# A change to a kernel

A Trainium2 kernel in Tile. Each change is traced through the code before it is run; then its result is given, and at the end why.

## The inputs

From the reference program:

~~~python
D_MODEL = 2048
BATCH = 1
SEQ = 256
DEPTH = 2
GRID_W = 64
A_HEAD_DIM = 128
A_WIDTH = D_MODEL // 2
A_HEADS = A_WIDTH // A_HEAD_DIM
HGRN_CHUNK = 64
B_WIDTH = D_MODEL // 2
B_GROUP_DIM = 128
B_GROUPS = B_WIDTH // B_GROUP_DIM
B_CHUNK = 128
IN0_COLS = 5 * A_WIDTH + 2 * B_WIDTH
MIX0_WIDTH = A_WIDTH + B_WIDTH
C_HEAD_DIM = 128
C_Q_HEADS = D_MODEL // C_HEAD_DIM
C_KV_HEADS = C_Q_HEADS // 4
C_GROUP = C_Q_HEADS // C_KV_HEADS
C_Q_BLOCK = 128
ROPE_THETA = 10000.0
IN1_COLS = (C_Q_HEADS + 2 * C_KV_HEADS) * C_HEAD_DIM
MIX1_WIDTH = C_Q_HEADS * C_HEAD_DIM
D_FF = 5632
CONV_W = 3
N_EVEN = (DEPTH + 1) // 2
N_ODD = DEPTH // 2
ALPHA = (2.0 * DEPTH) ** 0.25
BETA = (8.0 * DEPTH) ** -0.25
LN_EPS = 1e-5
RMS_EPS = 1e-6
kernel_name = 'hybrid_hgrn2_gmlp_axialgqa_convffn_deepnorm'
_drawn_inputs = setup_inputs
def setup_inputs(seed: int = 0) -> dict:
    key = jax.random.key(seed)
    ks = jax.random.split(key, 24)
    f32 = jnp.float32
    def nrm(k, shape, scale):
        return jax.random.normal(k, shape, f32) * scale
    return {
        'x': nrm(ks[0], (BATCH, SEQ, D_MODEL), 1.0),
        'w_in_ab': nrm(ks[1], (N_EVEN, D_MODEL, IN0_COLS), D_MODEL ** -0.5),
        'hgrn_lb_table': nrm(ks[2], (DEPTH + 1, A_WIDTH), 0.1),
        'hgrn_norm_g': 1.0 + nrm(ks[3], (N_EVEN, A_WIDTH), 0.02),
        'gmlp_ln_g': 1.0 + nrm(ks[4], (N_EVEN, B_WIDTH), 0.02),
        'gmlp_ln_b': nrm(ks[5], (N_EVEN, B_WIDTH), 0.02),
        'gmlp_ws': nrm(ks[6], (N_EVEN, B_GROUPS, B_CHUNK, B_CHUNK), B_CHUNK ** -0.5),
        'gmlp_bias': 1.0 + nrm(ks[7], (N_EVEN, B_GROUPS, B_CHUNK), 0.02),
        'w_out_ab': nrm(ks[8], (N_EVEN, MIX0_WIDTH, D_MODEL), BETA * MIX0_WIDTH ** -0.5),
        'w_in_attn': nrm(ks[9], (N_ODD, D_MODEL, IN1_COLS), D_MODEL ** -0.5),
        'q_norm_g': 1.0 + nrm(ks[10], (N_ODD, C_HEAD_DIM), 0.02),
        'k_norm_g': 1.0 + nrm(ks[11], (N_ODD, C_HEAD_DIM), 0.02),
        'w_out_attn': nrm(ks[12], (N_ODD, MIX1_WIDTH, D_MODEL), BETA * MIX1_WIDTH ** -0.5),
        'ffn_up': nrm(ks[13], (DEPTH, D_MODEL, 2 * D_FF), D_MODEL ** -0.5),
        'ffn_conv_w': nrm(ks[14], (DEPTH, CONV_W, 2 * D_FF), CONV_W ** -0.5),
        'ffn_conv_b': nrm(ks[15], (DEPTH, 2 * D_FF), 0.02),
        'ffn_down': nrm(ks[16], (DEPTH, D_FF, D_MODEL), BETA * D_FF ** -0.5),
        'ln1_g': 1.0 + nrm(ks[17], (DEPTH, D_MODEL), 0.02),
        'ln1_b': nrm(ks[18], (DEPTH, D_MODEL), 0.02),
        'ln2_g': 1.0 + nrm(ks[19], (DEPTH, D_MODEL), 0.02),
        'ln2_b': nrm(ks[20], (DEPTH, D_MODEL), 0.02),
    }
def setup_inputs(seed=0):
    import zlib
    import numpy as np
    out = dict(_drawn_inputs(seed))
    spreads = {}
    factors = {'hgrn_lb_table': 5.983,
     'hgrn_norm_g': 8.0,
     'gmlp_ln_g': 8.0,
     'gmlp_ln_b': 8.0,
     'gmlp_bias': 8.0,
     'q_norm_g': 8.0,
     'k_norm_g': 8.0,
     'ffn_conv_b': 6.744}
    for name, (base, spread) in spreads.items():
        noise = np.random.default_rng([zlib.crc32(name.encode()), seed]).standard_normal(out[name].shape)
        drawn = base * np.exp(spread * noise) if base else spread * noise
        out[name] = __import__('jax').numpy.asarray(drawn.astype(out[name].dtype))
    for name, factor in factors.items():
        out[name] = (out[name] * factor).astype(out[name].dtype)
    return out
~~~

## The kernel

This version passes the check below. Parts that the changes do not touch are left out, as marked.

~~~python
import math
from contextlib import ExitStack
import concourse.bass as bass
import concourse.tile as tile
from concourse import mybir
from concourse._compat import with_exitstack
F32 = mybir.dt.float32
F32R = mybir.dt.float32r
I32 = mybir.dt.int32
AF = mybir.ActivationFunctionType
ALU = mybir.AluOpType
AX = mybir.AxisListType
P = 128
T = 256
D = 2048
KT = D // P
DFF = 5632
NUP = DFF // 256
NH = 8
ALPHA = 4.0 ** 0.25
# ... lines 21 to 26 stand in the diff
def trunk_kernel(
    ctx: ExitStack,
    tc: tile.TileContext,
    x_tok: bass.AP,
    x_fm: bass.AP,
    w_in0: bass.AP,
    w_out0: bass.AP,
    w_in1: bass.AP,
    w_out1: bass.AP,
    w_up: bass.AP,
    w_down: bass.AP,
    conv: bass.AP,
    ln_rows: bass.AP,
    small: bass.AP,
    gm_rows: bass.AP,
    gm_bias: bass.AP,
    gm_ws: bass.AP,
    qk_rows: bass.AP,
    ident_d: bass.AP,
    masks_d: bass.AP,
    rope_d: bass.AP,
    out: bass.AP,
):
    nc = tc.nc
    PS = bass.MemoryType.PSUM
    cst = ctx.enter_context(tc.tile_pool(name="cst", bufs=1))
    wst = ctx.enter_context(tc.tile_pool(name="wst", bufs=4))
    whl = ctx.enter_context(tc.tile_pool(name="whl", bufs=4))
    tiny = ctx.enter_context(tc.tile_pool(name="tiny", bufs=2))
    psp = ctx.enter_context(tc.tile_pool(name="psp", bufs=8, space=PS))
    xh = cst.tile([P, KT, T], F32R, name="xh")
    xl = cst.tile([P, KT, T], F32R, name="xl")
    xt = cst.tile([P, 2, D], F32, name="xt")
    row_g = cst.tile([P, D], F32, name="row_g")
    row_b = cst.tile([P, D], F32, name="row_b")
    ident = cst.tile([P, P], F32, name="ident")
    stats = cst.tile([P, 2, 4, 6], F32, name="stats")
    ln_eps = cst.tile([P, 1], F32, name="ln_eps")
    rms_eps = cst.tile([P, 1], F32, name="rms_eps")
    cv = cst.tile([P, NUP, 2, 2, 4], F32, name="cv")
    def bank():
        return psp.tile([P, 512], F32, name="ps")
# ... lines 69 to 78 stand in the diff
    def mm3(o, ah, al, bh, bl, start, stop):
        nc.tensor.matmul(o, ah, bh, start=start, stop=False, skip_group_check=True)
        nc.tensor.matmul(o, ah, bl, start=False, stop=False, skip_group_check=True)
        nc.tensor.matmul(o, al, bh, start=False, stop=stop, skip_group_check=True)
# ... lines 83 to 94 stand in the diff
    def fm_block(w, act, nkb):
        ps = [bank(), bank()]
        for kb in range(nkb):
            h, l = wtile(w[kb])
            for j in range(2):
                k = 2 * kb + j
                ah, al = act(k)
                for c in range(4):
                    o = ps[c // 2][:, (c % 2) * T:(c % 2 + 1) * T]
# ... lines 104 to 135 stand in the diff
        shape = list(v.shape)
        t = tiny.tile(shape, F32, name="nt%d" % shape[-1])
        nc.scalar.activation(t, v, AF.Ln)
        nc.scalar.activation(r, t, AF.Exp, scale=-0.5)
        nc.vector.tensor_mul(t, r, r)
# ... lines 141 to 150 stand in the diff
        nb = tiny.tile([P, 1], F32, name="nb")
        nc.vector.bn_aggr(mv, stats[:, tt])
# ... lines 153 to 195 stand in the diff
            blocks = {}
            def evac(b, ps):
                c = ev.tile([P, 4, T], F32, name="c")
                for i in range(4):
                    h = ps[i // 2][:, (i % 2) * T:(i % 2 + 1) * T]
                    prm = cv[:, b, i // 2, i % 2]
                    nc.scalar.activation(c[:, i], h, AF.Identity, bias=prm[:, 3:4], scale=prm[:, 1:2])
                    nc.vector.scalar_tensor_tensor(c[:, i, 1:T], h[:, 0:T - 1], prm[:, 0:1], c[:, i, 1:T], ALU.mult, ALU.add)
                    nc.vector.scalar_tensor_tensor(c[:, i, 0:T - 1], h[:, 1:T], prm[:, 2:3], c[:, i, 0:T - 1], ALU.mult, ALU.add)
                nc.scalar.activation(c[:, 0:2], c[:, 0:2], AF.Silu)
                nc.gpsimd.tensor_mul(c[:, 0:2], c[:, 0:2], c[:, 2:4])
                ah = actp.tile([P, 2, T], F32R, name="ah")
                al = actp.tile([P, 2, T], F32R, name="al")
                split(ah, al, c[:, 0:2])
                blocks[b] = (ah, al)
# ... lines 211 to 229 stand in the diff
        mixp = st0.enter_context(tc.tile_pool(name="mixp", bufs=1))
        mh = mixp.tile([P, KT, T], F32R, name="mh")
        ml = mixp.tile([P, KT, T], F32R, name="ml")
        def m_act(k):
            return mh[:, k], ml[:, k]
        with ExitStack() as st1:
            gp = st1.enter_context(tc.tile_pool(name="gp", bufs=1))
            c0 = st1.enter_context(tc.tile_pool(name="c0", bufs=1))
            ones = c0.tile([P, P], F32, name="ones")
            msk = c0.tile([P, 2, P], I32, name="msk")
            sm0 = c0.tile([P, 2 * T], F32, name="sm0")
            sm1 = c0.tile([P, 2 * T], F32, name="sm1")
            cm = [sm0, sm1]
            sc0 = c0.tile([P, 2 * T], F32, name="sc0")
            sc1 = c0.tile([P, 2 * T], F32, name="sc1")
            sc = [sc0, sc1]
            smal = c0.tile([P, 32], F32, name="smal")
            lb = c0.tile([P, NH], F32, name="lb")
            oml = c0.tile([P, NH], F32, name="oml")
            gmw = c0.tile([P, NH, P], F32, name="gmw")
# ... lines 250 to 258 stand in the diff
                    nc.vector.memset(cm[d].rearrange("p (n c) -> p n c", c=64)[:, :, d * 63:d * 63 + 1], 0.0)
                    nc.vector.memset(sc[d], 0.0)
                tb = smal[:, 0:24].rearrange("p (j h) -> p j h", j=3)
                e3 = c0.tile([P, 3, NH], F32, name="e3")
                nc.vector.tensor_max(lb, tb[:, 0], tb[:, 1])
                nc.vector.tensor_max(lb, lb, tb[:, 2])
                for j in range(3):
                    nc.vector.tensor_sub(e3[:, j], tb[:, j], lb)
                nc.scalar.activation(e3, e3, AF.Exp)
                nc.vector.tensor_add(oml, e3[:, 0], e3[:, 1])
                nc.vector.tensor_add(oml, oml, e3[:, 2])
                nc.vector.reciprocal(oml, oml)
# ... lines 271 to 282 stand in the diff
                for tt in range(2):
                    nc.scalar.copy(t[:, tt], ps[tt])
                iv[c] = t
            def q_evac(p, ps):
                q = gp.tile([P, 512], F32, name="q", bufs=1)
                gs = gp.tile([P, 512], F32, name="gs", bufs=2)
                nc.scalar.copy(q, ps[0])
                nc.scalar.activation(gs, ps[1], AF.Sigmoid)
                for i in range(2):
                    cs = slice(i * T, i * T + T)
                    h = 2 * p + i
                    nc.vector.scalar_tensor_tensor(gs[:, cs], ps[1][:, cs], ng[:, h:h + 1], gs[:, cs], ALU.mult, ALU.mult)
                return q, gs
            def f_evac(p, ps, q):
                res = []
                for d in range(2):
# ... lines 299 to 304 stand in the diff
                    tcl = gp.tile([P, 512], F32, name="tcl", bufs=2)
                    td = gp.tile([P, 512], F32, name="td", bufs=2)
                    tk = gp.tile([P, 512], F32, name="tk", bufs=1)
                    dec = gp.tile([P, 8], F32, name="dec", bufs=4)
                    for i in range(2):
                        h = 2 * p + i
                        cs = slice(i * T, i * T + T)
                        nc.vector.tensor_scalar(ta[:, cs], ta[:, cs], oml[:, h:h + 1], lb[:, h:h + 1], ALU.mult, ALU.add)
                    nc.gpsimd.tensor_scalar(tk, ta, -1.0, 1.0, ALU.mult, ALU.add)
                    nc.scalar.activation(ta, ta, AF.Ln)
                    if d == 0:
                        nc.vector.tensor_tensor_scan(tb, cm[0], ta, 0.0, ALU.mult, ALU.add)
                    else:
                        def rev(a):
                            return bass.AP(a.tensor, a.offset + 511, [list(a.ap[0]), [-1, 512]])
                        nc.vector.tensor_tensor_scan(rev(tb[:, 0:512]), rev(cm[1][:, 0:512]), rev(ta[:, 0:512]), 0.0, ALU.mult, ALU.add)
# ... lines 321 to 323 left out
                    last = 63 if d == 0 else 0
                    b_mid = _ap(tb[:, mid:mid + 1], [64, 8], [0, 64])
                    b_last = _ap(tb[:, last:last + 1], [64, 8], [0, 64])
                    nc.vector.tensor_sub(v3(ta), v3(tb), b_mid)
                    nc.vector.tensor_sub(v3(tcl), v3(tb), b_last)
                    nc.scalar.activation(td, ta, AF.Exp)
                    nc.scalar.activation(ta, ta, AF.Exp, scale=-1.0)
                    nc.scalar.activation(tb, tb, AF.Exp)
                    nc.scalar.activation(tcl, tcl, AF.Exp, scale=-1.0)
                    nc.vector.tensor_copy(dec, v3(tb)[:, :, last])
                    nc.vector.tensor_mul(td, td, q)
                    nc.vector.tensor_mul(ta, ta, tk)
                    nc.gpsimd.tensor_mul(tcl, tcl, tk)
                    nc.gpsimd.tensor_mul(tb, tb, q)
                    res[d] = (td, ta, tb, tcl, dec)
                return res
# ... lines 340 to 345 stand in the diff
                    for i in range(2):
                        for tt in range(2):
                            cs = slice(i * T + tt * P, i * T + tt * P + P)
                            mm(ps[:, cs], ke[:, cs], qe[:, cs], start=(i == 0 and tt == 0), stop=True)
# ... lines 350 to 357 stand in the diff
                    for d in range(2):
                        for tt in range(2):
                            c = (2 * d + tt) * P
# ... lines 361 to 367 stand in the diff
                    for d, n in ((0, 0), (0, 2), (1, 2), (0, 1), (1, 3), (1, 1)):
                        r = slice((n % 2) * 64, (n % 2) * 64 + 64)
                        a = len([key for key in at if key[1] % 2 == n % 2])
                        o = pk[n % 2][:, a * P:a * P + P]
                        at[d, n] = o
                        mm(o, kd[r, 2 * d + n // 2], v[r, n // 2, hc[i]:hc[i] + P], start=(a == 0), stop=True)
                    for d in range(2):
                        order = (0, 1, 2) if d == 0 else (3, 2, 1)
                        nc.scalar.copy(S[:, d, 0], at[d, order[0]])
                        for a in (1, 2):
                            nn = i * 4 + order[a]
# ... lines 379 to 385 stand in the diff
                    for tt in range(2):
                        cs = slice(i * T + tt * P, i * T + tt * P + P)
                        for d in range(2):
                            mm(po[:, cs], v[:, tt, vs], sc[d][:, cs], start=(i == 0 and tt == 0 and d == 0), stop=False)
                    for d in range(2):
                        for a in range(3):
                            n = a + 1 if d == 0 else 2 - a
                            cs = slice(i * T + n * 64, i * T + n * 64 + 64)
                            mm(po[:, cs], states[i][:, d, a], res[d][2][:, cs], start=False, stop=(d == 1 and a == 2))
                yield
                sq = gp.tile([P, 512], F32, name="sq", bufs=1)
# ... lines 397 to 405 stand in the diff
                nc.vector.scalar_tensor_tensor(nw, pm, rms_eps, nw, ALU.add, ALU.mult)
                nc.vector.tensor_scalar(nw, nw, -0.5, 1.5, ALU.mult, ALU.add)
                nc.gpsimd.tensor_mul(r0, r0, gs)
                nc.vector.tensor_mul(sq, po, nw)
                nc.vector.tensor_mul(sq, sq, r0)
                split(mh[:, 2 * p:2 * p + 2], ml[:, 2 * p:2 * p + 2], sq.rearrange("p (h t) -> p h t", h=2))
            def v_evac(c, ps):
                v = row_b.rearrange("p (a c) -> p a c", a=2)
                for tt in range(2):
                    nc.scalar.copy(v[:, tt, c * 512:c * 512 + 512], ps[tt])
                    nc.vector.bn_stats(stats[:, tt, c], v[:, tt, c * 512:c * 512 + 512])
# ... lines 417 to 422 stand in the diff
                    rs = tiny.tile([P, 1], F32, name="rs")
                    nc.vector.bn_aggr(mv, stats[:, tt, 0:2])
                    nc.vector.tensor_scalar(ve, mv[:, 1:2], LN_EPS, None, ALU.add)
                    rstd_of(rs, ve)
                    for c in range(2):
                        cs = slice(c * 512, c * 512 + 512)
# ... lines 429 to 435 stand in the diff
                        g = 2 * a + i
                        for tt in range(2):
                            c = (2 * i + tt) * P
                            mm(ps[:, c:c + P], v[:, tt, g * P:g * P + P], gmw[:, g], start=(i == 0 and tt == 0), stop=True)
                    s = gp.tile([P, 512], F32, name="ta" if a < 2 else "tb", bufs=2)
                    nc.vector.tensor_add(s.rearrange("p (g a t) -> p g a t", g=2, a=2),
                                         ps.rearrange("p (g a t) -> p g a t", g=2, a=2),
                                         _ap(gmb[:, 2 * a, 0:1], [P, 2], [0, 2], [1, P]))
                    sts.append(s)
                    yield
            def u_evac(c, ps):
                for b in range(2):
                    s = sts[2 * c + b]
                    k = NH + 4 * c + 2 * b
                    nc.vector.tensor_mul(s, s, ps[b])
                    split(mh[:, k:k + 2], ml[:, k:k + 2], s.rearrange("p (h t) -> p h t", h=2))
            order = ["I0", "Q0", "F0", "Q1", "F1", "Q2", "I1", "F2", "Q3", "F3", "V0", "V1", "U0", "U1"]
# ... lines 453 to 464 stand in the diff
                    consts2()
                if kind == "I":
                    i_evac(i, ps)
                elif kind == "Q":
                    qg[i] = q_evac(i, ps)
                elif kind == "F":
                    side.append(hgrn(i, f_evac(i, ps, qg[i][0]), qg[i][1]))
                elif kind == "V":
                    v_evac(i, ps)
                    if i == 1:
                        side.append(gmlp())
                else:
# ... lines 477 to 484 stand in the diff
        ml1 = mixp.tile([P, KT, T], F32R, name="ml1")
        def m1_act(k):
            return mh1[:, k], ml1[:, k]
        with ExitStack() as st1:
            ap = st1.enter_context(tc.tile_pool(name="ap", bufs=1))
            rope = ap.tile([P, 2, 2, P], F32, name="rope")
            rq = ap.tile([P, 2, 2, P], F32, name="rq")
            rk = ap.tile([P, 2, 2, P], F32, name="rk")
            kh = ap.tile([P, 4, T], F32R, name="kh")
# ... lines 494 to 505 stand in the diff
                t2 = ap.tile([P, 4, P], F32, name="t2", bufs=1)
                ss = tiny.tile([P, 4], F32, name="ss")
                rs = tiny.tile([P, 4], F32, name="rs4")
                pv = ps.rearrange("p (h d) -> p h d", h=4)
                nc.scalar.copy(q, pv)
                nc.scalar.activation(t1, pv, AF.Square)
                nc.vector.tensor_reduce(ss, t1, AX.X, ALU.add)
                nc.vector.tensor_scalar(ss, ss, 1.0 / P, RMS_EPS, ALU.mult, ALU.add)
                rstd_of(rs, ss)
                nc.vector.tensor_mul(q, q, _ap(rs[:, 0:1], [1, 4], [0, P]))
                nc.vector.tensor_mul(t1, q, _ap(tab[:, tt, 0, 0:1], [0, 4], [1, P]))
                for a in range(2):
                    nc.gpsimd.tensor_mul(_ap(t2[:, 0, 32 * a:32 * a + 1], [P, 4], [64, 2], [1, 32]),
# ... lines 519 to 524 stand in the diff
                ts = slice(tt * P, tt * P + P)
                split(oh[:, :, ts], ol[:, :, ts], pt.rearrange("p (h t) -> p h t", h=4))
            def attention(c, ps):
# ... lines 528 to 538 stand in the diff
                        mm3(pp[:, tt * T:tt * T + T], qh[:, i, ts], ql[:, i, ts], kh[:, c], kl[:, c],
                            start=(tt == 0), stop=True)
                    mx = tiny.tile([P, 2], F32, name="mx")
                    sm = tiny.tile([P, 2], F32, name="sm")
                    nc.vector.tensor_reduce(mx, pp.rearrange("p (a s) -> p a s", a=2), AX.X, ALU.max)
                    nc.vector.tensor_scalar(mx, mx, -scale, None, ALU.mult)
                    pr = ap.tile([P, 2, T], F32, name="pr", bufs=2)
                    for tt in range(2):
                        nc.scalar.activation(pr[:, tt], pp[:, tt * T:tt * T + T], AF.Exp,
                                             bias=mx[:, tt:tt + 1], scale=scale, accum_out=sm[:, tt:tt + 1])
# ... lines 549 to 581 stand in the diff
    return np.ascontiguousarray(w.reshape(k // 256, 2, 128, n // 512, 512).transpose(3, 0, 2, 1, 4))
def _layout(np, i):
    g = {k: np.asarray(v) for k, v in i.items()}
    d = {}
    x = g["x"][0]
    d["x_tok"] = x.reshape(2, 128, 2048)
    d["x_fm"] = x.T.reshape(16, 128, 256).transpose(1, 0, 2)
# ... lines 589 to 591 left out
    for name in _ORDER0:
        kind, n = name[0], int(name[1])
        if kind in "IUV":
            o = off[kind.lower()] + 512 * n
            cols.append(w[:, o:o + 512])
        else:
            for part in ("q", "g") if kind == "Q" else ("fw", "bw"):
                o = off[part] + 256 * n
                cols.append(w[:, o:o + 256])
    d["w_in0"] = _blocks(np, np.concatenate(cols, axis=1))
    d["w_out0"] = _blocks(np, g["w_out_ab"][0])
    w = g["w_in_attn"][0]
    d["w_in1"] = _blocks(np, np.concatenate([w[:, 2048:2560], w[:, 2560:3072], w[:, :2048]], axis=1))
    d["w_out1"] = _blocks(np, g["w_out_attn"][0])
    d["w_up"] = np.stack([
        _blocks(np, u.reshape(2048, 2, 22, 256).transpose(0, 2, 1, 3).reshape(2048, 11264)) for u in g["ffn_up"]])
    d["w_down"] = np.stack([_blocks(np, u) for u in g["ffn_down"]])
    cw = np.concatenate([g["ffn_conv_w"], g["ffn_conv_b"][:, None]], axis=1)
    d["conv"] = cw.reshape(2, 4, 2, 22, 2, 128).transpose(0, 5, 3, 2, 4, 1)
    d["ln_rows"] = np.stack([g["ln1_g"], g["ln1_b"], g["ln2_g"], g["ln2_b"]], axis=1)
    d["small"] = np.concatenate([g["hgrn_lb_table"].reshape(24, 128), g["hgrn_norm_g"].reshape(8, 128)], axis=0).T
    d["gm_rows"] = np.concatenate([g["gmlp_ln_g"], g["gmlp_ln_b"]], axis=0)
    d["gm_bias"] = g["gmlp_bias"].reshape(1, 1024)
    d["gm_ws"] = g["gmlp_ws"][0].transpose(2, 0, 1)
# ... lines 616 to 618 left out
    d["qk_rows"] = np.concatenate([qg, swap(qg), kg, swap(kg)])[None]
    d["ident"] = np.eye(128, dtype=np.float32)
# ... lines 621 to 629 left out
    d["rope"] = np.stack([cos, sin], axis=1).reshape(2, 128, 2, 128).transpose(1, 0, 2, 3).astype(np.float32)
    return {k: np.ascontiguousarray(v) for k, v in d.items()}
_INS = ["x_tok", "x_fm", "w_in0", "w_out0", "w_in1", "w_out1", "w_up", "w_down", "conv", "ln_rows", "small",
        "gm_rows", "gm_bias", "gm_ws", "qk_rows", "ident", "masks", "rope"]
def _build(data):
    import concourse.bacc as _bacc
    nc = _bacc.Bacc("TRN2", target_bir_lowering=False, num_devices=1)
    arrays, args = {}, []
    for name in _INS:
        a = data[name]
# ... lines 640 to 646 stand in the diff
    import numpy as _np
    from concourse.bass_utils import run_bass_kernel_spmd as _run
    nc, arrays = _build(_layout(_np, inputs))
    r = _run(nc, [arrays], core_ids=[0])
    return r.results[0]["out_0_dram"].reshape(1, 256, 2048)
~~~

## The check

Each version is built for the chip and then run in the instruction-level simulator with its race detector on. The run must end, and the outputs must be finite and agree with the reference within bounds. A version can fail by a data race, a semaphore race, a deadlock, NaN or inf, wrong values, a read of memory that it has not written, or a refusal by the build. The simulator fills memory that was never written with NaN and refuses most reads of bytes that still belong to an earlier tile. Tile gives a tile its slot at its first write; tiles of one tag take their slots in the order in which the code first writes them, while other ready work may be reordered; a deadlock over slots is found when the kernel is built.

## Change 1, to the kernel above

~~~diff
--- before.py
+++ after.py
@@ -21,6 +21,7 @@
 LN_EPS = 1e-5
 RMS_EPS = 1e-6
 ACT_BUFS = 12
+HOLD = 4
 def _ap(ap, *dims):
     return bass.AP(ap.tensor, ap.offset, [list(ap.ap[0])] + [list(d) for d in dims])
 @with_exitstack
@@ -69,10 +70,10 @@
     def split(h, l, src):
         nc.scalar.copy(h, src)
         nc.vector.tensor_sub(l, src, h.bitcast(F32))
-    def wtile(src):
+    def wtile(src, pool=None):
         s = wst.tile([P, 2, 512], F32, name="s")
-        h = whl.tile([P, 2, 512], F32R, name="h")
-        l = whl.tile([P, 2, 512], F32R, name="l")
+        h = (pool or whl).tile([P, 2, 512], F32R, name="h")
+        l = (pool or whl).tile([P, 2, 512], F32R, name="l")
         nc.sync.dma_start(s, src)
         split(h, l, s)
         return h, l
@@ -83,12 +84,16 @@
     def mm(o, a, b, start, stop):
         nc.tensor.matmul(o, a, b, start=start, stop=stop, skip_group_check=True)
     side = []
+    nxt_id = [0]
     def tick():
         if side:
             try:
                 next(side[0])
             except StopIteration:
                 side.pop(0)
+    def wait(n):
+        for _ in range(n):
+            yield
     def flush():
         while side:
             tick()
@@ -104,32 +109,27 @@
                     cs = slice(c * P, c * P + P)
                     mm3(o, h[:, j, cs], l[:, j, cs], ah, al,
                         start=(k == 0 and c % 2 == 0), stop=(k == 2 * nkb - 1))
-            tick()
+                tick()
         return ps
-    def tm_block(w, act, kbs, hold=0, done=None):
-        ps = [bank(), bank()]
-        n = len(kbs)
-        def part(i, hl, tt):
+    class TmBlock:
+        def __init__(self, w, act, kbs):
+            self.w, self.act, self.kbs, self.ps = w, act, kbs, [bank(), bank()]
+        def part(self, i, hl, tt):
+            n, ts = len(self.kbs), slice(tt * P, tt * P + P)
             for j in range(2):
-                ah, al = act(2 * kbs[i] + j)
-                ts = slice(tt * P, tt * P + P)
-                mm3(ps[tt], ah[:, ts], al[:, ts], hl[0][:, j], hl[1][:, j],
+                ah, al = self.act(2 * self.kbs[i] + j)
+                mm3(self.ps[tt], ah[:, ts], al[:, ts], hl[0][:, j], hl[1][:, j],
                     start=(i == 0 and j == 0), stop=(i == n - 1 and j == 1))
-        for i in range(n - hold):
-            hl = wtile(w[kbs[i]])
-            part(i, hl, 0)
-            part(i, hl, 1)
-            tick()
-        if hold:
-            hls = [wtile(w[kbs[i]]) for i in range(n - hold, n)]
-            for tt in range(2):
-                for i, hl in zip(range(n - hold, n), hls):
-                    part(i, hl, tt)
-                done(ps[tt], tt)
-        elif done is not None:
-            done(ps[0], 0)
-            done(ps[1], 1)
-        return ps
+        def both(self, lo, hi):
+            for i in range(lo, hi):
+                hl = wtile(self.w[self.kbs[i]])
+                self.part(i, hl, 0)
+                tick()
+                self.part(i, hl, 1)
+                tick()
+            return self
+    def tm_block(w, act, kbs):
+        return TmBlock(w, act, kbs).both(0, len(kbs)).ps
     def x_act(k):
         return xh[:, k], xl[:, k]
     def rstd_of(r, v):
@@ -141,10 +141,12 @@
         nc.vector.tensor_mul(t, t, v)
         nc.vector.tensor_scalar(t, t, -0.5, 1.5, ALU.mult, ALU.add)
         nc.vector.tensor_mul(r, r, t)
+    def load(dst, src):
+        tc.keep_in_program_order(nc.sync.dma_start(dst, src))
     def load_rows(layer, which):
         for dst, i in ((row_g, 2 * which), (row_b, 2 * which + 1)):
-            nc.sync.dma_start(dst, ln_rows[layer, i].partition_broadcast(P))
-    def ln_half(tt, final):
+            load(dst, ln_rows[layer, i].partition_broadcast(P))
+    def ln_stat(tt):
         mv = tiny.tile([P, 2], F32, name="mv")
         ve = tiny.tile([P, 1], F32, name="ve")
         rs = tiny.tile([P, 1], F32, name="rs")
@@ -153,43 +155,95 @@
         nc.vector.tensor_scalar(ve, mv[:, 1:2], LN_EPS, None, ALU.add)
         rstd_of(rs, ve)
         nc.vector.scalar_tensor_tensor(nb, mv[:, 0:1], -1.0, rs, ALU.mult, ALU.mult)
-        for q in range(4):
-            cs = slice(q * 512, q * 512 + 512)
-            z = xt[:, tt, cs]
-            if q % 2 == 0:
-                nc.vector.scalar_tensor_tensor(z, z, mv[:, 0:1], row_g[:, cs], ALU.subtract, ALU.mult)
-                nc.vector.scalar_tensor_tensor(z, z, rs, row_b[:, cs], ALU.mult, ALU.add)
-            else:
-                nc.scalar.activation(z, z, AF.Identity, bias=nb, scale=rs)
-                nc.gpsimd.tensor_mul(z, z, row_g[:, cs])
-                nc.gpsimd.tensor_add(z, z, row_b[:, cs])
-            if final:
-                nc.sync.dma_start(out[tt, :, cs], z)
-                continue
-            pt = bank()
-            for i in range(4):
-                nc.tensor.transpose(pt[:, i * P:i * P + P], xt[:, tt, q * 512 + i * P:q * 512 + i * P + P], ident)
-            ts = slice(tt * P, tt * P + P)
-            pv = pt.rearrange("p (k t) -> p k t", k=4)
-            split(xh[:, 4 * q:4 * q + 4, ts], xl[:, 4 * q:4 * q + 4, ts], pv)
-    def resid(n, last, scaled=True, final=False):
-        def done(ps, tt):
-            z = xt[:, tt, n * 512:n * 512 + 512]
-            if scaled:
-                nc.vector.scalar_tensor_tensor(z, z, ALPHA, ps, ALU.mult, ALU.add)
-            else:
-                nc.vector.tensor_add(z, z, ps)
-            if last:
-                nc.vector.bn_stats(stats[:, tt, n], z)
-                if n == 3:
-                    ln_half(tt, final)
-        return done
-    def out_proj(w, act, korder, layer):
-        for n in range(4):
-            tm_block(w[n], act, korder, hold=4 if n == 3 else 0, done=resid(n, True))
-    def ffn(layer, final):
+        return mv, rs, nb
+    def ln_norm(tt, q, st, on_dve, final):
+        mv, rs, nb = st
+        cs = slice(q * 512, q * 512 + 512)
+        z = xt[:, tt, cs]
+        if on_dve:
+            nc.vector.scalar_tensor_tensor(z, z, mv[:, 0:1], row_g[:, cs], ALU.subtract, ALU.mult)
+            nc.vector.scalar_tensor_tensor(z, z, rs, row_b[:, cs], ALU.mult, ALU.add)
+        else:
+            nc.scalar.activation(z, z, AF.Identity, bias=nb, scale=rs)
+            nc.gpsimd.tensor_mul(z, z, row_g[:, cs])
+            nc.gpsimd.tensor_add(z, z, row_b[:, cs])
+        if final:
+            nc.sync.dma_start(out[tt, :, cs], z)
+    def ln_turn(tt, q):
+        pt = bank()
+        for i in range(4):
+            c = q * 512 + i * P
+            nc.tensor.transpose(pt[:, i * P:i * P + P], xt[:, tt, c:c + P], ident)
+        ts = slice(tt * P, tt * P + P)
+        split(xh[:, 4 * q:4 * q + 4, ts], xl[:, 4 * q:4 * q + 4, ts], pt.rearrange("p (k t) -> p k t", k=4))
+    def resid(ps, tt, n, last, scaled):
+        z = xt[:, tt, n * 512:n * 512 + 512]
+        if scaled:
+            nc.vector.scalar_tensor_tensor(z, z, ALPHA, ps, ALU.mult, ALU.add)
+        else:
+            nc.vector.tensor_add(z, z, ps)
+        if last:
+            nc.vector.bn_stats(stats[:, tt, n], z)
+    def ln_tables():
+        tc.keep_in_program_order(nc.scalar.preload_act_table_set("natural_log_exp_and_others"))
+    def boundary(w, act, kbs, n, scaled, nxt):
+        final = nxt is None
+        E = mybir.EngineType
+        with tc.tile_pool(name="hold%d" % nxt_id[0], bufs=HOLD) as hold:
+            nxt_id[0] += 1
+            blk = TmBlock(w, act, kbs)
+            m = len(kbs) - HOLD
+            blk.both(0, m)
+            ln_tables()
+            with tc.manual_schedule(engines={E.PE, E.DVE, E.Activation, E.Pool}):
+                hls = [wtile(w[kbs[m + i]], hold) for i in range(HOLD)]
+                for i in range(HOLD):
+                    blk.part(m + i, hls[i], 0)
+                if not final:
+                    nb = TmBlock(nxt, x_act, list(range(KT // 2)))
+                    nls = [wtile(nxt[i]) for i in range(HOLD)]
+                resid(blk.ps[0], 0, n, True, scaled)
+                st = ln_stat(0)
+                for q in (0, 1, 2, 3):
+                    ln_norm(0, q, st, q in (0, 3), final)
+                for i in range(HOLD):
+                    blk.part(m + i, hls[i], 1)
+                if not final:
+                    ln_turn(0, 0)
+                    nb.part(0, nls[0], 0)
+                    nb.part(1, nls[1], 0)
+                    ln_turn(0, 1)
+                resid(blk.ps[1], 1, n, True, scaled)
+                st = ln_stat(1)
+                for q in (0, 1, 2, 3):
+                    ln_norm(1, q, st, q in (0, 3), final)
+                if final:
+                    return None
+                nb.part(2, nls[2], 0)
+                nb.part(3, nls[3], 0)
+                ln_turn(1, 0)
+                nb.part(0, nls[0], 1)
+                nb.part(1, nls[1], 1)
+                ln_turn(1, 1)
+                nls += [wtile(nxt[i], hold) for i in (4, 5)]
+                nb.part(2, nls[2], 1)
+                for q in (2, 3):
+                    ln_turn(0, q)
+                    ln_turn(1, q)
+                nb.part(3, nls[3], 1)
+                for i in range(HOLD, KT // 2):
+                    hl = nls[i] if i < 6 else wtile(nxt[i], hold)
+                    nb.part(i, hl, 0)
+                    nb.part(i, hl, 1)
+            return nb.ps
+    def out_proj(w, act, nxt):
+        for n in range(3):
+            ps = tm_block(w[n], act, list(range(8)))
+            for tt in range(2):
+                resid(ps[tt], tt, n, True, True)
+        return boundary(w[3], act, list(range(8)), 3, True, nxt)
+    def ffn(layer, first, nxt):
         load_rows(layer, 1)
-        nc.sync.dma_start(cv, conv[layer])
         with ExitStack() as st:
             actp = st.enter_context(tc.tile_pool(name="actp%d" % layer, bufs=ACT_BUFS))
             ev = st.enter_context(tc.tile_pool(name="ev%d" % layer, bufs=2))
@@ -211,19 +265,39 @@
             def a_act(k):
                 ah, al = blocks[k // 2]
                 return ah[:, k % 2], al[:, k % 2]
+            def turn(ps):
+                us = []
+                for tt in range(2):
+                    u = ev.tile([P, 512], F32, name="u")
+                    nc.scalar.copy(u, ps[tt])
+                    us.append(u)
+                for _ in range(4):
+                    yield
+                pf = [bank(), bank()]
+                for c in range(4):
+                    for tt in range(2):
+                        o = (c % 2) * T + tt * P
+                        nc.tensor.transpose(pf[c // 2][:, o:o + P], us[tt][:, c * P:c * P + P], ident)
+                evac(0, pf)
             half = NUP // 2
             for ph in range(2):
                 for b in range(ph * half, ph * half + half):
-                    evac(b, fm_block(w_up[layer, b], x_act, KT // 2))
+                    if b == 0:
+                        side.append(turn(first))
+                    else:
+                        evac(b, fm_block(w_up[layer, b], x_act, KT // 2))
+                flush()
                 kbs = list(range(ph * half, ph * half + half))
                 for n in range(4):
-                    tm_block(w_down[layer, n], a_act, kbs, hold=4 if ph == 1 and n == 3 else 0,
-                             done=resid(n, ph == 1, scaled=(ph == 0), final=final))
-    for g in range(4):
-        s = wst.tile([P, 2, 512], F32, name="s")
-        sv = s.rearrange("p j c -> p (j c)").rearrange("p (k t) -> p k t", k=4)
-        nc.sync.dma_start(sv, x_fm[:, 4 * g:4 * g + 4])
-        split(xh[:, 4 * g:4 * g + 4], xl[:, 4 * g:4 * g + 4], sv)
+                    if ph == 1 and n == 3:
+                        return boundary(w_down[layer, n], a_act, kbs, n, False, nxt)
+                    ps = tm_block(w_down[layer, n], a_act, kbs)
+                    for tt in range(2):
+                        resid(ps[tt], tt, n, ph == 1, ph == 0)
+    def x_load(gp, kb):
+        s = gp.tile([P, 512], F32, name=("ta", "tb", "td")[kb % 3], bufs=2).rearrange("p (k t) -> p k t", k=2)
+        nc.sync.dma_start(s, x_fm[:, 2 * kb:2 * kb + 2])
+        split(xh[:, 2 * kb:2 * kb + 2], xl[:, 2 * kb:2 * kb + 2], s)
     nc.vector.memset(ln_eps, LN_EPS)
     nc.vector.memset(rms_eps, RMS_EPS)
     with ExitStack() as st0:
@@ -250,9 +324,9 @@
             gmb = c0.tile([P, NH, P], F32, name="gmb")
             ng = smal[:, 24:32]
             def consts():
-                nc.sync.dma_start(ident, ident_d)
-                nc.sync.dma_start(msk, masks_d)
-                nc.sync.dma_start(smal, small)
+                load(ident, ident_d)
+                load(msk, masks_d)
+                load(smal, small)
                 nc.vector.memset(ones, 1.0 / P)
                 for d in range(2):
                     nc.vector.memset(cm[d], 1.0)
@@ -271,12 +345,12 @@
                 nc.vector.tensor_mul(lb, e3[:, 0], oml)
                 nc.vector.tensor_scalar(oml, lb, -1.0, 1.0, ALU.mult, ALU.add)
             def consts2():
-                nc.sync.dma_start(gmw, gm_ws)
-                nc.sync.dma_start(gmb.rearrange("p g t -> p (g t)"), gm_bias[0].partition_broadcast(P))
-                nc.sync.dma_start(row_g[:, 0:1024], gm_rows[0].partition_broadcast(P))
-                nc.sync.dma_start(row_g[:, 1024:2048], gm_rows[1].partition_broadcast(P))
+                load(gmw, gm_ws)
+                load(gmb.rearrange("p g t -> p (g t)"), gm_bias[0].partition_broadcast(P))
+                load(row_g[:, 0:1024], gm_rows[0].partition_broadcast(P))
+                load(row_g[:, 1024:2048], gm_rows[1].partition_broadcast(P))
                 for tt in range(2):
-                    nc.sync.dma_start(xt[:, tt], x_tok[tt])
+                    load(xt[:, tt], x_tok[tt])
             iv = {}
             def i_evac(c, ps):
                 t = gp.tile([P, 2, 512], F32, name="iv", bufs=1)
@@ -299,6 +373,7 @@
                     ta = gp.tile([P, 512], F32, name="ta", bufs=2)
                     nc.scalar.activation(ta, ps[d], AF.Sigmoid)
                     res.append([ta])
+                ln_tables()
                 for d in range(2):
                     ta = res[d][0]
                     tb = gp.tile([P, 512], F32, name="tb", bufs=2)
@@ -340,6 +415,7 @@
             def hgrn(p, res, gs):
                 v = iv[p // 2]
                 hc = [(2 * p + i) % 4 * P for i in range(2)]
+                yield from wait(5)
                 for d in range(2):
                     qe, ke = res[d][0], res[d][1]
                     ps = bank()
@@ -350,8 +426,7 @@
                     mb = _ap(msk[:, d, 0:1], [0, 4], [1, P])
                     nc.vector.copy_predicated(sc[d].rearrange("p (a t) -> p a t", a=4), mb,
                                               ps.rearrange("p (a t) -> p a t", a=4))
-                    yield
-                po = None
+                    yield from wait(2)
                 states = []
                 for i in range(2):
                     pt = bank()
@@ -361,7 +436,7 @@
                             nc.tensor.transpose(pt[:, c:c + P], res[d][3][:, i * T + tt * P:i * T + tt * P + P], ident)
                     kd = gp.tile([P, 4, P], F32, name="kd", bufs=1)
                     nc.scalar.copy(kd.rearrange("p a t -> p (a t)"), pt)
-                    yield
+                    yield from wait(3)
                     S = gp.tile([P, 2, 3, P], F32, name="S", bufs=2)
                     pk = [bank(), bank()]
                     at = {}
@@ -379,7 +454,7 @@
                             nc.vector.scalar_tensor_tensor(S[:, d, a], S[:, d, a - 1], res[d][4][:, nn:nn + 1],
                                                            at[d, order[a]], ALU.mult, ALU.add)
                     states.append(S)
-                    yield
+                    yield from wait(3)
                 po = bank()
                 for i in range(2):
                     vs = slice(hc[i], hc[i] + P)
@@ -397,9 +472,11 @@
                 r0 = gp.tile([P, 512], F32, name="r0", bufs=1)
                 nw = gp.tile([P, 512], F32, name="nw", bufs=1)
                 nc.scalar.activation(sq, po, AF.Square)
+                yield from wait(3)
                 pm = bank()
                 mm(pm, ones, sq, start=True, stop=True)
                 yield
+                ln_tables()
                 nc.scalar.activation(nw, pm, AF.Ln, bias=rms_eps)
                 nc.scalar.activation(r0, nw, AF.Exp, scale=-0.5)
                 nc.vector.tensor_mul(nw, r0, r0)
@@ -417,6 +494,7 @@
             sts = []
             def gmlp():
                 v = row_b.rearrange("p (a c) -> p a c", a=2)
+                ln_tables()
                 for tt in range(2):
                     mv = tiny.tile([P, 2], F32, name="mv")
                     ve = tiny.tile([P, 1], F32, name="ve")
@@ -429,7 +507,7 @@
                         cb = slice(1024 + c * 512, 1024 + c * 512 + 512)
                         nc.vector.scalar_tensor_tensor(v[:, tt, cs], v[:, tt, cs], mv[:, 0:1], row_g[:, cs], ALU.subtract, ALU.mult)
                         nc.vector.scalar_tensor_tensor(v[:, tt, cs], v[:, tt, cs], rs, row_g[:, cb], ALU.mult, ALU.add)
-                yield
+                yield from wait(5)
                 for a in range(4):
                     ps = bank()
                     for i in range(2):
@@ -453,12 +531,18 @@
             qg = {}
             for n, name in enumerate(order):
                 kind, i = name[0], int(name[1])
-                if kind in "IV":
+                if n == 0:
+                    blk = TmBlock(w_in0[0], x_act, list(range(8)))
+                    for kb in range(8):
+                        x_load(gp, kb)
+                        blk.both(kb, kb + 1)
+                    ps = blk.ps
+                elif kind in "IV":
                     ps = tm_block(w_in0[n], x_act, list(range(8)))
                 else:
+                    ps = fm_block(w_in0[n], x_act, 8)
                     if name == "U0":
                         flush()
-                    ps = fm_block(w_in0[n], x_act, 8)
                 if n == 0:
                     consts()
                 if n == 1:
@@ -477,8 +561,9 @@
                     u_evac(i, ps)
             flush()
         load_rows(0, 0)
-        out_proj(w_out0, m_act, list(range(8)), 0)
-    ffn(0, False)
+        load(cv, conv[0])
+        up0 = out_proj(w_out0, m_act, w_up[0, 0])
+    in1 = ffn(0, up0, w_in1[0])
     with ExitStack() as st0:
         mixp = st0.enter_context(tc.tile_pool(name="mixq", bufs=1))
         mh1 = mixp.tile([P, KT, T], F32R, name="mh1")
@@ -494,12 +579,14 @@
             kl = ap.tile([P, 4, T], F32R, name="kl")
             vh = ap.tile([P, 2, 512], F32R, name="vh")
             vl = ap.tile([P, 2, 512], F32R, name="vl")
-            nc.sync.dma_start(rope, rope_d)
-            nc.sync.dma_start(row_g[:, 0:512], qk_rows[0].partition_broadcast(P))
+            load(rope, rope_d)
+            load(row_g[:, 0:512], qk_rows[0].partition_broadcast(P))
             for dst, o in ((rq, 0), (rk, 256)):
                 for c in range(2):
                     nc.vector.tensor_mul(dst[:, :, c], rope[:, :, c], _ap(row_g[:, o + c * P:o + c * P + 1], [0, 2], [1, P]))
             load_rows(1, 0)
+            load(cv, conv[1])
+            ln_tables()
             def norm_rope(ps, tt, tab, oh, ol):
                 q = ap.tile([P, 4, P], F32, name="qs", bufs=2)
                 t1 = ap.tile([P, 4, P], F32, name="t1", bufs=2)
@@ -519,6 +606,7 @@
                                          _ap(q[:, 0, 32 - 32 * a:33 - 32 * a], [P, 4], [64, 2], [1, 32]),
                                          _ap(tab[:, tt, 1, 32 * a:32 * a + 1], [0, 4], [64, 2], [1, 32]))
                 nc.vector.tensor_add(t1, t1, t2)
+                yield from wait(3)
                 pt = bank()
                 for i in range(4):
                     nc.tensor.transpose(pt[:, i * P:i * P + P], t1[:, i], ident)
@@ -528,11 +616,12 @@
                 qh = ap.tile([P, 4, T], F32R, name="qh", bufs=1)
                 ql = ap.tile([P, 4, T], F32R, name="ql", bufs=1)
                 for tt in range(2):
-                    norm_rope(ps[tt], tt, rq, qh, ql)
-                yield
+                    yield from norm_rope(ps[tt], tt, rq, qh, ql)
+                yield from wait(2)
                 scale = P ** -0.5
-                for i in range(4):
-                    hd = 4 * c + i
+                prs, ths = {}, {}
+                cs = slice(c * P, c * P + P)
+                def scores(i):
                     pp = bank()
                     for tt in range(2):
                         ts = slice(tt * P, tt * P + P)
@@ -549,33 +638,57 @@
                     nc.vector.reciprocal(sm, sm)
                     for tt in range(2):
                         nc.vector.tensor_scalar(pr[:, tt], pr[:, tt], sm[:, tt:tt + 1], None, ALU.mult)
-                    yield
+                    prs[i] = pr
+                def turn(i):
                     pt = bank()
                     for s in range(2):
                         for tt in range(2):
                             o = s * T + tt * P
-                            nc.tensor.transpose(pt[:, o:o + P], pr[:, tt, s * P:s * P + P], ident)
+                            nc.tensor.transpose(pt[:, o:o + P], prs[i][:, tt, s * P:s * P + P], ident)
                     th = ap.tile([P, 2, T], F32R, name="th", bufs=2)
                     tl = ap.tile([P, 2, T], F32R, name="tl", bufs=2)
                     split(th, tl, pt.rearrange("p (s t) -> p s t", s=2))
+                    ths[i] = th, tl
+                def values(i):
                     po = bank()
+                    th, tl = ths[i]
                     for s in range(2):
-                        cs = slice(c * P, c * P + P)
                         mm3(po[:, 0:T], vh[:, s, cs], vl[:, s, cs], th[:, s], tl[:, s], start=(s == 0), stop=(s == 1))
-                    split(mh1[:, hd], ml1[:, hd], po[:, 0:T])
-                    yield
-            ps = tm_block(w_in1[0], x_act, list(range(8)))
-            for tt in range(2):
-                norm_rope(ps[tt], tt, rk, kh, kl)
+                    split(mh1[:, 4 * c + i], ml1[:, 4 * c + i], po[:, 0:T])
+                for a in range(6):
+                    if a >= 2:
+                        values(a - 2)
+                        yield
+                    if 1 <= a < 5:
+                        turn(a - 1)
+                        yield
+                    if a < 4:
+                        scores(a)
+                        yield
+            def k_side(ps):
+                for tt in range(2):
+                    yield from norm_rope(ps[tt], tt, rk, kh, kl)
+            side.append(k_side(in1))
             ps = tm_block(w_in1[1], x_act, list(range(8)))
             for tt in range(2):
                 split(vh[:, tt], vl[:, tt], ps[tt])
             for c in range(4):
                 ps = tm_block(w_in1[2 + c], x_act, list(range(8)))
                 side.append(attention(c, ps))
+            b0 = TmBlock(w_out1[0], m1_act, list(range(8)))
+            b1 = TmBlock(w_out1[1], m1_act, list(range(8)))
+            b0.both(0, 6)
+            b1.both(0, 6)
             flush()
-        out_proj(w_out1, m1_act, list(range(8)), 1)
-    ffn(1, True)
+            for n, blk in ((0, b0), (1, b1)):
+                blk.both(6, 8)
+                for tt in range(2):
+                    resid(blk.ps[tt], tt, n, True, True)
+        ps = tm_block(w_out1[2], m1_act, list(range(8)))
+        for tt in range(2):
+            resid(ps[tt], tt, 2, True, True)
+        up1 = boundary(w_out1[3], m1_act, list(range(8)), 3, True, w_up[1, 0])
+    ffn(1, up1, None)
 _ORDER0 = ["I0", "Q0", "F0", "Q1", "F1", "Q2", "I1", "F2", "Q3", "F3", "V0", "V1", "U0", "U1"]
 def _blocks(np, w):
     k, n = w.shape
@@ -640,7 +753,7 @@
         arrays[f"in_{name}_dram"] = a
         args.append(nc.dram_tensor(f"in_{name}_dram", a.shape, mybir.dt.from_np(a.dtype), kind="ExternalInput").ap())
     args.append(nc.dram_tensor("out_0_dram", (2, 128, 2048), F32, kind="ExternalOutput").ap())
-    with tile.TileContext(nc) as tc:
+    with tile.TileContext(nc, schedule_with_timeline_sim=True) as tc:
         trunk_kernel(tc, *args)
     return nc, arrays
 def kernel(**inputs):
~~~

### Trace

1. The diff, hunk by hunk:
 - `HOLD = 4`; `wtile` takes an optional pool for tags `h`, `l`.
 - `wait(n)`; `fm_block` now ticks once per `j`, so 16 ticks over 8 blocks. `TmBlock.both` ticks after each `part`, two per index.
 - `load` keeps some DMAs in program order; `ln_half` becomes `ln_stat`, `ln_norm`, `ln_turn`.
 - `boundary`: pool `hold` (tags `h`, `l`, 4 slots each), a manual order on four engines, and the first block of the next product.
 - `ffn` gets `first` and transposes it in `turn` (tag `u` in `ev`). `x_load` uses tags `ta`, `tb`, `td`.
 - `hgrn`, `gmlp`, `norm_rope` and `attention` get more yields; U0's `flush` moves after its product.
 - The second output projection runs `b0.both(0, 6)` and `b1.both(0, 6)` before `flush()`.
 - Table preloads; `schedule_with_timeline_sim=True`.

2. Space in `ffn`, bytes per partition.
 - `cst`: `xh`, `xl`, `xt` 49152, rows 16384, `ident` 512, `stats` 192, two small tiles padded to 64, `cv` 1408: 67712.
 - `wst` 16384 and `whl` 32768: 116864. `tiny`, about ten tags of two 32-byte slots: 640, giving 117504.
 - `actp` 2·12·2048 = 49152: 166656. `ev` `c` 8192 and `u` 4096: 178944. `hold` 2·4·4096 = 32768: 211712.
 The Trainium skill's SBUF page gives 224 KiB less 16 KiB of scratch, about 208 KiB. The total fits with about 1,200 to spare.

3. `boundary`, data order. Does `nb` read `xh` before `ln_turn` fills it? `ln_turn(0, 0)` writes k 0 to 3 for the first 128 tokens; `nb.part(0, nls[0], 0)` reads k 0, 1 and `part(1)` reads 2, 3. `ln_turn(0, 1)` writes 4 to 7 before `part(2)` and `part(3)`. The second token half follows the same pattern, `ln_turn(1, 0)` before parts 0 and 1, `ln_turn(1, 1)` before parts 2 and 3. Turns for q 2 and 3 precede parts 4 to 7. The old products read `m_act`, `a_act` or `m1_act`, not `xh`, so overwriting `xh` harms none of them.

4. `boundary`, slots. `hold` receives `hls` 0 to 3, then `nls` 4 to 7. The last reads of `hls`, `blk.part(m + i, hls[i], 1)`, stand before `wtile(nxt[i], hold)` in program order, so each slot frees in turn. The four `nls` from `whl` match its four slots. PSUM holds two banks of `blk`, two of `nb` and a moving `pt`, within eight. Closed.

5. `turn` in `ffn`. `first[tt]` is [token, 512]; the transposes put column group c at `pf[c // 2]`, offset `(c % 2) * T + tt * P`, which is where `fm_block` puts it. The first tick copies, and the fifth tick of b = 1 writes block 0's `ah`, `al`, ahead of block 1's. `flush()` stands before the down product. Closed.

6. `hgrn` slots: yields 5 + 4 + 12 + 1 + 3 + 1 = 26, so 27 ticks. Does `ta` (2 slots) stall F1? Q1 and F1 give 32 ticks, so task 0 ends before `f_evac(1)`. Q2 and I1 give 32, so task 1 releases `iv` before `i_evac(1)`. Q3 and F3 do it for task 2, V0 and V1 for task 3. `gs` has two slots and its third user comes at Q2, after task 0. `x_load` frees its `ta`, `tb`, `td` at the split. U0's product reads only `xh`, `xl`, and `sts` is read after `flush`. Closed.

7. `attention` slots: `turn(a - 1)` stands before `scores(a)`, so `pr` of two slots suffices; `values(a - 2)` precedes `turn(a - 1)`, so `th` does too. PSUM at `b1`: `b0` 2, `b1` 2, the waiting attention's `ps` 2, two left for working tiles that take one at a time. Closed.

8. Early output products: who writes `mh1` before `b0` reads it? `b0.both(0, 6)` reads k = 2·i + j for i 0 to 5, heads 0 to 11. Heads 8 to 11 come from `attention(2)` by `split(mh1[:, 4 * c + i], ml1[:, 4 * c + i], po[:, 0:T])`. No flush stands between, so tick counts decide.
 - `k_side`: 6 yields, 7 ticks, done inside `w_in1[1]`'s 16.
 - One attention: 3 + 3 yields from the two `norm_rope` calls, 2 from `wait(2)`, 12 in the loop: 20 yields, 21 ticks. Resumption 9 runs `scores(0)`, 10 `turn(0)`, 11 `scores(1)`, 12 `values(0)`, 13 `turn(1)`, 14 `scores(2)`, 15 `values(1)`, 18 `values(2)`, 20 `values(3)`.
 - c = 1's product: 16 ticks to attention 0. c = 2's: 5 finish attention 0, 11 go to attention 1. c = 3's: 10 finish attention 1, 6 go to attention 2.
 - `b0`, i = 0: reads heads 0, 1, written. i = 3: heads 6, 7, written by attention 1. After i = 3, eight ticks: attention 2 stands at 14.
 - `b0.part(4, hl, 0)` reads heads 8 and 9. Head 8 was written at resumption 12; head 9 is written at 15, one tick later in the code.
 - `b0.part(5, hl, 0)` stands at 16 and `part(5, hl, 1)` at 17; heads 10 and 11 come at 18 and 20.

9. Does Tile's ordering repair this? Tile traces dependencies in code order: a read traced before the write gets no edge from it, and the later write instead waits for the read. So the matmuls of `b0` on k = 9, 10, 11 read `mh1`, `ml1` columns that no instruction has written under those names.

10. What is in those bytes? The pool `mixq` opens after `ffn(0, ...)` released `actp0`, and its region, above the permanent pools, held those tiles. The columns are therefore another tile's old data, or unwritten.

11. `b1.both(0, 6)` starts at attention 2's 18 and reaches `part(4)` after 8 more ticks, past 20, so it is served. The remaining places: table preloads touch no data, and the `cv` loads stand before their evacuations.

12. Weighed: slot and space questions close, the space narrowly. The read in step 8 happens on every schedule, since the code order itself puts reads of head 9 to 11 before their writes. The expected first failure is a refused read of `mh1`/`ml1` columns in `b0.part(4, hl, 0)`, with wrong numbers only if the read were allowed.

Verdict before the run: it reads memory that it has not written, or goes out of bounds (chance of passing: 4 in 100).

### Result

The version read memory that it had not written, or went out of bounds.

~~~text
RuntimeError: Attempt to read data for sbuf tensor mh1_12116 (id: 1472) accessed memory that's potentially conflicting with
  - ah_10772 (line 261, id: 1277)
~~~

## Trying a fix

Step 8 found it: `b0` reads heads 9 to 11 of `mh1_12116` (id 1472) before `attention(2)` writes them. `ah_10772` (line 261, id 1277) is the older tile of step 10. The repair must supply eight more ticks before index 4; running `b1`'s first indices supplies them.

~~~diff
--- before.py
+++ after.py
@@ -678,6 +678,7 @@
             b0 = TmBlock(w_out1[0], m1_act, list(range(8)))
             b1 = TmBlock(w_out1[1], m1_act, list(range(8)))
-            b0.both(0, 6)
-            b1.both(0, 6)
+            for lo, hi in ((0, 4), (4, 6)):
+                b0.both(lo, hi)
+                b1.both(lo, hi)
             flush()
             for n, blk in ((0, b0), (1, b1)):
~~~

Indices 0 to 3 of both blocks read heads 0 to 7, which are complete, and give 16 ticks. `attention(2)` starts them at 6 and needs 15 to end, so heads 8 to 11 are written before index 4. PSUM holds two banks each for `b0`, `b1` and the waiting `ps`; two remain for working tiles taken singly. The second layer's boundaries have not yet run, but the first layer used the same code. Chance of passing: 88 in 100.

The patched version passed the check.

The run confirms that the patched order builds and passes; the patched version was not run on a chip. The patch cures the fault and gives up `b0`'s and `b1`'s uninterrupted six indices; both blocks still run six before `flush()`. Two sentences are wrong: "must supply eight more ticks" (four put `part(5, hl, 0)` at resumption 20, the last writer), and "the first layer used the same code" (`ffn(1, up1, None)` takes the `final` path there first).

## Why change 1 failed

The check refuses most reads of bytes that still belong to an earlier tile, this matmul's among them, and here the code order itself puts the read before its writer, so Tile has no earlier write on which the read could wait. Before the change, `flush()` preceded the whole output projection, and every head was written by then. A chip's result would be wrong: the matmuls would sum stale bytes (not run).

The trace in hindsight. Step 8 decided it, and its counts recheck: 20 yields and 21 ticks per attention, 16 then 5 and 11, then 10 and 6, and 14 at `b0.part(4, hl, 0)`.

Step 9 overstates: "the matmuls of `b0` on k = 9, 10, 11 read" unwritten columns. For k = 9 only `part(4, hl, 0)` does; `part(4, hl, 1)` comes after resumption 15, when `values(1)` has run.

Step 10 offered old data or unwritten bytes; the message bears out an older tile by naming `ah`. The space sum of step 2 recounts to 211712. The patched version's pass means that the check finds no second fault behind the first.

To carry over. When a product is moved ahead of a `flush()` while side generators still write its operand, count the generator's resumptions against the ticks issued before each part, and compare every head's writing resumption with the first part that reads it.
